# A change to a kernel

A Trainium2 kernel in raw Bass. Each change is traced through the code before it is run; then its result is given, and at the end why.

## The inputs

From the reference program:

~~~python
D_MODEL = 1024
BATCH = 1
SEQ = 512
DEPTH = 2
DEC_BATCH = 8
DEC_SEQ = 16
PAST_LEN = 128
CHUNK = 64
GROUP_W = D_MODEL // 4
HEAD_DIM = 64
N_HEADS_G = GROUP_W // HEAD_DIM
POOL_WINDOWS = (2, 4, 8, 16)
POOL_GW = GROUP_W // len(POOL_WINDOWS)
POOL_STATE = max(POOL_WINDOWS) - 1
CONV_W = 3
RWKV_DECAY_RANK = 32
RWKV_A_RANK = 32
RWKV_GATE_RANK = 64
RWKV_IN = 3 * GROUP_W + RWKV_DECAY_RANK + RWKV_A_RANK + RWKV_GATE_RANK
RWKV_SPLITS = (GROUP_W, 2 * GROUP_W, 3 * GROUP_W, 3 * GROUP_W + RWKV_DECAY_RANK,
               3 * GROUP_W + RWKV_DECAY_RANK + RWKV_A_RANK)
POOL_IN = GROUP_W
CONV_IN = 3 * GROUP_W
SB_IN = 3 * GROUP_W
PROJ_IN = POOL_IN + RWKV_IN + CONV_IN + SB_IN
PROJ_SPLITS = (POOL_IN, POOL_IN + RWKV_IN, POOL_IN + RWKV_IN + CONV_IN)
D_FF = 256 * ((8 * D_MODEL // 3 + 255) // 256)
Q_BLOCK = 128
RMS_EPS = 1e-6
GN_EPS = 64e-5
kernel_name = 'hybrid_stream_encoder_step'
_drawn_inputs = setup_inputs
def setup_inputs(seed: int = 0) -> dict:
    key = jax.random.key(seed)
    kk = jax.random.split(key, 32)
    L, D, G, H, N = DEPTH, D_MODEL, GROUP_W, N_HEADS_G, HEAD_DIM
    def nrm(i, shape, s):
        return jax.random.normal(kk[i], shape, jnp.float32) * s
    return {
        'x_prompt': nrm(0, (BATCH, SEQ, D), 1.0),
        'x_sample': nrm(1, (DEC_BATCH, DEC_SEQ, D), 1.0),
        'cache_sb_k': nrm(2, (L, DEC_BATCH, PAST_LEN, H, N), 1.0),
        'cache_sb_v': nrm(3, (L, DEC_BATCH, PAST_LEN, H, N), 1.0),
        'state_wkv': nrm(4, (L, DEC_BATCH, H, N, N), 0.5),
        'state_shift': nrm(5, (L, DEC_BATCH, RWKV_IN), 1.0),
        'state_conv': nrm(6, (L, DEC_BATCH, CONV_W - 1, G), 1.0),
        'state_pool': nrm(7, (L, DEC_BATCH, POOL_STATE, G), 1.0),
        'norm_g': 1.0 + nrm(8, (L, 6, D), 0.05),
        'ffn_w_gate': nrm(9, (L, 2, D, D_FF), D ** -0.5),
        'ffn_w_up': nrm(10, (L, 2, D, D_FF), D ** -0.5),
        'ffn_w_down': nrm(11, (L, 2, D_FF, D), D_FF ** -0.5),
        'w_in': nrm(12, (L, D, PROJ_IN), D ** -0.5),
        'w_out': nrm(13, (L, D, D), D ** -0.5),
        'pool_w': nrm(14, (L, len(POOL_WINDOWS), POOL_GW, POOL_GW), POOL_GW ** -0.5),
        'pool_scale': 1.0 + nrm(15, (L, G), 0.1),
        'rwkv_mu': jax.random.uniform(kk[16], (L, RWKV_IN), jnp.float32),
        'rwkv_w0': jax.random.uniform(kk[17], (L, G), jnp.float32, -6.0, -1.0),
        'rwkv_w2': nrm(18, (L, RWKV_DECAY_RANK, G), 0.1),
        'rwkv_a0': nrm(19, (L, G), 0.1),
        'rwkv_a2': nrm(20, (L, RWKV_A_RANK, G), 0.1),
        'rwkv_g2': nrm(21, (L, RWKV_GATE_RANK, G), RWKV_GATE_RANK ** -0.5),
        'rwkv_k_k': 1.0 + nrm(22, (L, G), 0.1),
        'rwkv_k_a': 1.0 + nrm(23, (L, G), 0.1),
        'rwkv_r_k': nrm(24, (L, H, N), 0.1),
        'rwkv_ln_w': 1.0 + nrm(25, (L, G), 0.05),
        'rwkv_ln_b': nrm(26, (L, G), 0.02),
        'conv_w': nrm(27, (L, CONV_W, G), CONV_W ** -0.5),
    }
def setup_inputs(seed=0):
    import zlib
    import numpy as np
    out = dict(_drawn_inputs(seed))
    spreads = {}
    factors = {'rwkv_ln_w': 3.159, 'rwkv_ln_b': 7.579}
    for name, (base, spread) in spreads.items():
        noise = np.random.default_rng([zlib.crc32(name.encode()), seed]).standard_normal(out[name].shape)
        drawn = base * np.exp(spread * noise) if base else spread * noise
        out[name] = __import__('jax').numpy.asarray(drawn.astype(out[name].dtype))
    for name, factor in factors.items():
        out[name] = (out[name] * factor).astype(out[name].dtype)
    return out
~~~

## The kernel

This version passes the check below. Parts that the changes do not touch are left out, as marked.

~~~python
import math
from contextlib import ExitStack
import concourse.bass as bass
from concourse import mybir
from concourse.alu_op_type import AluOpType as ALU
F32 = mybir.dt.float32
F32R = mybir.dt.float32r
ACT = mybir.ActivationFunctionType
P = 128
DEPTH, D, TP, NSTR, TS, PAST = 2, 1024, 512, 8, 16, 128
T = TP + NSTR * TS
TT = T // P
# ... lines 13 to 23 left out
RC = RWKV_IN // P
# ... lines 25 to 27 left out
NSLOT = 4
# ... lines 29 to 112 left out
            done += within + behind
            yield p, k, steps[:within], steps[within:]
# ... lines 115 to 125 stand in the diff
        "tails_ready", "tails_out", "pool_in", "v_out", "masks_cast", "attn_split",
        "centred", "inverse_rows", "sample_centred", "sample_states", "yr_ready", "sample_inverse_rows", "sample_yr_ready", "mixed"),
}
STEP_OF = {name: (group, k) for group, names in STEPS.items() for k, name in enumerate(names)}
def nth(l, name):
    group, k = STEP_OF[name]
    return l * len(STEPS[group]) + k + 1
def build(nc, io):
    es = ExitStack()
    with es:
        sems = {}
        def sem(name):
            name = STEP_OF[name][0] if name in STEP_OF else name
            if name not in sems:
                sems[name] = es.enter_context(nc.semaphore(name))
            return sems[name]
# ... lines 142 to 144 left out
        WHI = [sb(f"w_hi{s}", [P, SLOTS, P], F32R) for s in range(NSLOT)]
        WLO, RAW = [], []
        for s in range(NSLOT):
# ... lines 148 to 152 left out
        EXPS = sb("exps", [P, 3, GC, 2 * P], stack=scope)
        scope.close()
        SCR = sb("scratch", [P, 2, T])
        ACC = sb("square_sums", [P, T])
# ... lines 157 to 166 left out
        Y = sb("y", [P, DC, T], stack=scope)
# ... lines 168 to 185 left out
        RULE_ROWS = sb("rule_rows", [P, 2 * TT, G], stack=scope)
# ... lines 187 to 220 left out
        YM = sb("y_mixer", [P, DC, T], stack=scope)
# ... lines 222 to 227 left out
        XS = sb("xs", [P, RC, T], stack=mix)
# ... lines 229 to 276 left out
        def pset(q):
            return PSF[:, q * 1024 + 128:q * 1024 + 128 + T]
# ... lines 279 to 294 left out
        def chunk(c):
            return H[:, c, 0, :], H[:, c, 1, :]
# ... lines 297 to 311 left out
        def weight_slots(n, c):
            return [(ffn_block(*divmod(n, 2)) + 2 * c + q) % NSLOT for q in (0, 1)]
# ... lines 314 to 340 left out
            return ap.unsqueeze(1).broadcast_to([P, NH, CH])
        XSF = XS[:].rearrange("p c t -> p (c t)")
        SNC = XSF[:, 4 * T:4 * T + NSTR * GC * HD].rearrange("p (b g n) -> p b g n", b=NSTR, g=GC)
        STC = BA[:].rearrange("p g t -> p (g t)")[:, 0:NSTR * GC * HD].rearrange("p (b g n) -> p b g n", b=NSTR, g=GC)
        NMU, NMK = [ap[:].rearrange("p g t -> p (g t)")[:, 0:NH * HSTR * HD].rearrange("p (h s n) -> p h s n", h=NH, s=HSTR) for ap in (KK, CS)]
        INV_ROWS = XSF[:, 0:TT * G]
        MEANS, SPREADS = [PS[:, 4:6, :], PS[:, 6, 0:GC * P].rearrange("p (g n) -> p g n", g=GC)], [PS[:, 4:6, :], PS[:, 7, 0:GC * P].rearrange("p (g n) -> p g n", g=GC)]
        PARTS = (slice(0, TP), slice(TP, T))
        TMP = [[PS[:, 6, 0:384], PS[:, 1, 0:384]], [PS[:, 6, 0:256], PS[:, 6, 256:512]]]
        POST_SUMS = [PS[:, 4, 0:3], PS[:, 7, 256:258]]
        POST_SPREAD = [PS[:, 5, 0:384], PS[:, 7, 0:256]]
        PRE_SUMS = [PS[:, 0, 0:3], PS[:, 5, 256:258]]
# ... lines 353 to 371 left out
        def out_block(l):
            return in_block(l) + NW
# ... lines 374 to 377 left out
        def pair_blocks(n, i, c):
            return [i + ((ffn_block(*divmod(n, 2)) + 2 * c + q) // NSLOT + 1) for q in (0, 1)]
        def tile_end(e, m):
            l, s = divmod(e, 3)
            return out_block(l) + m if s == 1 else down_block(l, s // 2, m, len(DOWN_CUTS) - 1)
        def late_tiles(e):
# ... lines 384 to 389 stand in the diff
            return e // 3 * 4 + (0, 1, 3)[e % 3] + i + 1
        def copies_before(e):
            return e // 3 * 17 + (0, 6, 11)[e % 3]
# ... lines 393 to 402 left out
        def _(sp):
            def load_block(b, src, n=SLOTS, later=0):
                s, u = b % NSLOT, b // NSLOT
# ... lines 406 to 413 left out
            def load_ffn(l, f):
                for i in range(1, WINO_FROM // 2 + 1):
                    load_pair(l, f, i)
                with sp.Fori(WINO_FROM // 2 + 1, FT // 2) as i:
                    for q in (1, 0, 3, 2):
                        b = ffn_block(l, f) + q
                        s, u = b % NSLOT, b // NSLOT
# ... lines 421 to 436 left out
            for l in range(DEPTH):
# ... lines 438 to 460 left out
                for m in range(2):
                    load_block(out_block(l) + m, w_out_v[l, :, :, m * P:(m + 1) * P])
# ... lines 463 to 469 left out
                load_block(out_block(l) + 2, w_out_v[l, :, :, 2 * P:3 * P])
# ... lines 471 to 474 left out
                load_block(out_block(l) + 3, w_out_v[l, :, :, 3 * P:4 * P])
# ... lines 476 to 480 left out
                sp.wait_ge(sem("lo_split"), l + 1)
                sp.dma_start(MASKS[:], io["consts"][:, MASKS_AT:NCON]).then_inc(sem("masks_loaded"), 16)
                sp.wait_ge(sem("values_turned"), nth(l, "values_turned"))
# ... lines 484 to 487 left out
                load_block(out_block(l) + 4, w_out_v[l, :, :, 4 * P:5 * P])
# ... lines 489 to 495 left out
                for m in range(5, DC):
                    load_block(out_block(l) + m, w_out_v[l, :, :, m * P:(m + 1) * P])
# ... lines 498 to 511 left out
        def _(pool):
            def low(b, n=SLOTS, later=0):
                s, u = b % NSLOT, b // NSLOT
                pool.wait_ge(sem(f"hi_ready{s}"), u + 1 + later)
                nc.gpsimd.tensor_tensor(WLO[s][:, 0:n], RAW[s][:, 0:n], WHI[s][:, 0:n].bitcast(F32), ALU.subtract).then_inc(sem(f"lo_ready{s}"), 1)
            def add_squares(p, g, k):
                pool.wait_ge(sem(f"squares{g}"), p * DC + k + 1)
                nc.gpsimd.tensor_tensor(ACC[:, GROUPS[g]], ACC[:, GROUPS[g]], SQ[:, k - 1, GROUPS[g]], ALU.add)
# ... lines 520 to 555 left out
            for l in range(DEPTH):
# ... lines 557 to 561 left out
                low(out_block(l) + 3)
# ... lines 563 to 571 left out
                pool.wait_ge(sem("values_out"), nth(l, "values_out"))
# ... lines 573 to 575 left out
                for m in range(4, DC):
                    low(out_block(l) + m)
# ... lines 578 to 580 left out
        def _(act):
            A = nc.scalar.activation
            def round_weights(b, n=SLOTS, later=0):
                s, u = b % NSLOT, b // NSLOT
# ... lines 585 to 591 left out
            def after_use(b):
                act.wait_ge(sem(f"block_used{b % NSLOT}"), b // NSLOT + 1)
# ... lines 594 to 598 left out
            def x_square(p, g, k):
                c = DC - 1 - k
                A(SQ[:, k - 1, GROUPS[g]] if k else ACC[:, GROUPS[g]], XT[:, c, GROUPS[g]], ACT.Square).then_inc(sem(f"squares{g}"), 1)
# ... lines 602 to 673 left out
            def y_square(e, m):
                act.wait_ge(sem("y_copied"), copies_before(e) + m + 1)
                if m >= 2:
                    act.wait_ge(sem("y_added"), adds_before(e) + m - 1)
                A(SGB if m else ACC[:], (YM if e % 3 == 1 else Y)[:, m, :], ACT.Square).then_inc(sem("y_squares"), 1)
# ... lines 679 to 772 left out
            for l in range(DEPTH):
                for name, (r, n) in VEC.items():
# ... lines 775 to 777 left out
                    elif name == "r_k":
# ... lines 779 to 782 left out
            for l in range(DEPTH):
# ... lines 784 to 789 left out
                A(XS[0:32, 6, :], XS[0:32, 6, :], ACT.Tanh)
                A(XS[64:128, 6, :], XS[64:128, 6, :], ACT.Sigmoid)
                act.drain().then_inc(sem("gates_ready"), 1)
                for t in range(4, NW):
                    if t < NW - 1:
                        round_weights(in_block(l) + t + 3)
                    if t == DECAY_AT:
                        act.wait_ge(sem("decay_in"), nth(l, "decay_in"))
                        for o in range(GC):
                            A(CS[:, o, :], pset(2 + o), ACT.Sigmoid, bias=vec(l, "w0", o))
                        act.drain().then_inc(sem("decay_ready"), 1)
                    if t == A_AT:
                        act.wait_ge(sem("a_in"), nth(l, "a_in"))
                        for o in range(GC):
                            A(BA[:, o, :], pset(2 + o), ACT.Sigmoid, bias=vec(l, "a0", o))
                        act.drain().then_inc(sem("a_ready"), 1)
                    if t == GATE_AT:
                        act.wait_ge(sem("gate_in"), nth(l, "gate_in"))
                        for o in range(GC):
                            A(GA[:, o, :], pset(2 + o), ACT.Copy)
# ... lines 810 to 813 left out
                    if t == POOL_AT:
                        act.wait_ge(sem("conv_ready"), nth(l, "conv_ready"))
                        act.wait_ge(sem("pool_out"), nth(l, "pool_out"))
                        for g in range(GC):
                            A(CV[:, 2 + g, :], pset(2 + g), ACT.Copy, scale=vec(l, "pool_scale", g))
# ... lines 819 to 860 left out
                for it in range(UNITS):
# ... lines 862 to 875 left out
                    if it == UNITS - 2:
                        act.wait_ge(sem("attn_done"), l * UNITS + 2 * GC)
                        A(attn_rows(1, 0), PROMPT_OUT[1], ACT.Copy).then_inc(sem("attn_late_hi"), 1)
                act.wait_ge(sem("attn_done"), (l + 1) * UNITS)
                A(H[:, 6:8, 0, TP:T], SAMPLE_OUT, ACT.Copy).then_inc(sem("attn_sample_hi"), 1)
                A(attn_rows(0, 0), PROMPT_OUT[0], ACT.Copy).then_inc(sem("attn_hi"), 1)
                act.wait_ge(sem("values_turned"), nth(l, "values_turned"))
                A(RULE_ROWS[:, 0:4].rearrange("p t n -> p (t n)"), PSF[:, 0:4 * G], ACT.Copy)
                A(RULE_ROWS[:, 8], PSF[:, 4 * G:5 * G], ACT.Copy)
                act.drain().then_inc(sem("values_out"), 1)
                round_weights(in_block(l) + NW + 2)
                round_weights(out_block(l) + 3)
                def intra(p, k, within):
# ... lines 889 to 903 left out
                    if p == 2 and update and v == 0:
                        act.wait_ge(sem("stateT_in"), nth(l, "stateT_in"))
                        A(STC.rearrange("p b g n -> p (b g n)"), PSF[:, 6 * 512:8 * 512], ACT.Copy).then_inc(sem("stateT_out"), 1)
                    if p == 2 and update and v == 1:
                        act.wait_ge(sem("state_rhs_in"), nth(l, "state_rhs_in"))
                        A(TOK[:, 1, 0, :].rearrange("p (g c n) -> p c g n", g=GC, c=NCH), PS[:, 6:8, 0:P].rearrange("p c (g n) -> p c g n", g=GC), ACT.Copy).then_inc(sem("state_rhs_out"), 1)
                    if not update:
# ... lines 911 to 916 stand in the diff
                        exps(p + 1)
                def chain(t, c, part):
# ... lines 919 to 934 left out
                act.wait_ge(sem("var_in"), nth(l, "var_in"))
                A(HCOLS[:, 0:PT * NH], PS[:, 7, 0:PT * NH], ACT.Sqrt, bias=EPSC[:, 2:3], scale=1.0 / HD).then_inc(sem("var_root"), 1)
                act.wait_ge(sem("sample_var_in"), nth(l, "sample_var_in"))
                A(HCOLS[:, PT * NH:], PS[:, 6, G:G + NH], ACT.Sqrt, bias=EPSC[:, 2:3], scale=1.0 / HD).then_inc(sem("sample_var_root"), 1)
# ... lines 939 to 946 left out
                for m in range(5):
                    if m:
                        round_weights(out_block(l) + m + 3)
# ... lines 950 to 959 left out
        def _(dve):
            V = nc.vector
            fence = dve.drain
            def diagonal(g):
# ... lines 964 to 966 left out
                return V.tensor_tensor(ACC[:, GROUPS[g]].rearrange("p (i n) -> p i n", i=n), IDENT.unsqueeze(1).broadcast_to([P, n, P]),
                                       GCOLS[g].unsqueeze(2).broadcast_to([P, n, P]), ALU.mult)
            def y_add(g):
                V.tensor_tensor(ACC[:, GROUPS[g]], ACC[:, GROUPS[g]], SCR[:, 0, GROUPS[g]], ALU.add)
            def after_use(b):
                dve.wait_ge(sem(f"block_used{b % NSLOT}"), b // NSLOT + 1)
            def y_tiles(e):
                Yb = YM if e % 3 == 1 else Y
                for m in range(late_tiles(e)[0]):
# ... lines 976 to 982 stand in the diff
                        fence().then_inc(sem("y_added"), 1)
            def cross(p):
# ... lines 985 to 987 left out
                Yb = YM if s0 == 1 else Y
                def late(i, g):
# ... lines 990 to 994 left out
                    V.tensor_copy(Yb[:, m, GROUPS[g]], psetg(late_set(m), g)).then_inc(sem(f"late_copied{g}"), 1)
# ... lines 996 to 1001 left out
                def spread_y(g, k, n):
                    c = DC - 1 - k
                    V.tensor_tensor(TMP[g][n], Yb[:, c, GROUPS[g]], POST_SPREAD[g], ALU.mult)
                def add_x(g, k, n):
                    c = DC - 1 - k
                    V.scalar_tensor_tensor(out=XT[:, c, GROUPS[g]], in0=TMP[g][n], scalar=vec(l0, "norm_g", (2 * s0 + 1) * DC + c),
                                           in1=XT[:, c, GROUPS[g]], op0=ALU.mult, op1=ALU.add).then_inc(sem(f"x_ready{g}"), 1)
# ... lines 1009 to 1029 left out
                def rstd_kept(g):
                    dve.wait_ge(sem(f"norm_spread{g}"), 2 * p + 1)
                    V.tensor_copy(ACC[:, GROUPS[g]].rearrange("p (i n) -> p i n", n=P), PRE_SPREAD[g])
                if p:
# ... lines 1034 to 1037 left out
                    V.tensor_copy(Yb[:, DC - 1, GROUPS[0]], psetg(1, 0))
                    post_rstd(0)
                    late(0, 1)
                if p == 3 * DEPTH:
# ... lines 1042 to 1046 left out
                    for k in range(DC):
                        c = DC - 1 - k
                        V.scalar_tensor_tensor(out=Yb[:, c, GROUPS[1]], in0=Yb[:, c, GROUPS[1]], scalar=vec(l0, "norm_g", (2 * s0 + 1) * DC + c),
# ... lines 1050 to 1077 left out
            def gate_up(n, b0, j):
                for k, (dst, name) in enumerate(((SGB, "gate_scaled"), (HB, "up_scaled"))):
                    after_use(b0 + 2 * j + k)
                    V.tensor_tensor(dst, pset(2 * (j % 2) + k), ACC[:], ALU.mult).then_inc(sem(name), 1)
# ... lines 1082 to 1086 left out
            def token_sums(n, l, f):
# ... lines 1088 to 1095 left out
                for c in range(KHALF):
                    V.scalar_tensor_tensor(out=TURNED_RAW[:, SECOND, c, 1, :], in0=XT[:, c, EARLY], scalar=g[c], in1=TBANKS[:, c], op0=ALU.mult, op1=ALU.add)
# ... lines 1098 to 1143 left out
            def second_sum(n, i, c):
# ... lines 1145 to 1147 left out
                V.tensor_tensor(U2S[:], bank(c, B_), P1S[:], ALU.add).then_inc(sem("u2_kept"), 1)
            def third_sum(n, i, c):
                k = pair_count(n, i, c) + 1
                dve.wait_ge(sem("p7_in"), k)
                V.tensor_tensor(U3S[:], bank(c, B_), P1S[:], ALU.add)
                fence()
                V.tensor_tensor(bank(c, B_), bank(c, C_), U3S[:], ALU.add).then_inc(sem("c22_made"), 1)
            def up_out(n, i, c):
                dve.wait_ge(sem(f"block_used{weight_slots(n, c)[1]}"), pair_blocks(n, i, c)[1])
                V.tensor_tensor(bank(c, D_), bank(c, D_), U3S[:], ALU.add)
                fence()
                V.tensor_tensor(by_half(HB), two_banks(c, D_), by_half(ACC[:]), ALU.mult)
                fence().then_inc(sem("up_scaled"), 1)
            def gate_sum(n, i, c):
                dve.wait_ge(sem("p3_in"), pair_count(n, i, c) + 1)
                V.tensor_tensor(bank(c, C_), bank(c, C_), U2S[:], ALU.add)
            def gate_out(n, i, c):
                fence()
                dve.wait_ge(sem(f"block_used{weight_slots(n, c)[0]}"), pair_blocks(n, i, c)[0])
                V.tensor_tensor(two_banks(c, A_), two_banks(c, A_), by_half(ACC[:]), ALU.mult)
# ... lines 1168 to 1216 left out
            def vecs_out(l):
# ... lines 1218 to 1220 left out
                V.tensor_scalar(KA1S[l][:], LVS[l][:, VEC["k_a"][0]:VEC["k_a"][0] + GC], -1.0, 1.0, ALU.mult, ALU.add)
# ... lines 1222 to 1233 left out
            for l in range(DEPTH):
# ... lines 1235 to 1237 left out
                def u_evac(t):
                    w, q = W_TILES[t], t if t < 4 else t % 2
                    after_use(in_block(l) + t)
                    src = pset(q)
                    if w in W_RWKV or w in W_POOL:
                        c, pre = (w - GC, 1) if w in W_RWKV else (w, POOL_ST)
                        dp, ds = (RWP, RWS) if w in W_RWKV else (PBP, PBS)
                        V.tensor_tensor(dp[:, c, pre:pre + TP], src[:, 0:TP], ACC[:, 0:TP], ALU.mult)
                        V.tensor_tensor(ds[:, c, :, pre:], by_stream(src[:, TP:T]), by_stream(ACC[:, TP:T]), ALU.mult).then_inc(sem("u_out"), 1)
                    else:
                        dst = SBQ[:, w - SB_FIRST, :] if w in W_SB else CV[:, w - W_CONV[0], :]
                        V.tensor_tensor(dst, src, ACC[:], ALU.mult).then_inc(sem("u_out"), 1)
                def token_shift(t):
                    c = W_RWKV[t] - GC
                    xp, xs = XS[:, c, 0:TP], XS[:, c, TP:T].rearrange("p (b t) -> p b t", b=NSTR)
# ... lines 1253 to 1255 left out
                    V.scalar_tensor_tensor(out=xp, in0=xp, scalar=vec(l, "mu", c), in1=RWP[:, c, 1:1 + TP], op0=ALU.mult, op1=ALU.add)
                    V.scalar_tensor_tensor(out=xs, in0=xs, scalar=vec(l, "mu", c), in1=RWS[:, c, :, 1:1 + TS], op0=ALU.mult, op1=ALU.add)
                R_, K_, V_ = XS[:, 0:2, :], XS[:, 2:4, :], XS[:, 4:6, :]
# ... lines 1259 to 1277 left out
                for g in range(GC):
                    V.tensor_scalar(KK[:, g, :], XS[:, 2 + g, :], vec(l, "k_k", g), None, ALU.mult)
# ... lines 1280 to 1295 left out
                for g in range(GC):
                    V.tensor_tensor_scan(CS[:, g, :], RESET, CSP[:, g, :], 0.0, ALU.mult, ALU.add)
# ... lines 1298 to 1301 left out
                for g in range(GC):
                    V.tensor_scalar(BV[:, g, :], BA[:, g, :], vec(l, "k_a", g), KA1S[l][:, g:g + 1], ALU.mult, ALU.add)
# ... lines 1304 to 1330 left out
                for g in range(GC):
                    yp, ys = CV[:, 2 + g, 0:TP], CV[:, 2 + g, TP:T].rearrange("p (b t) -> p b t", b=NSTR)
                    for w in range(CONV_W):
# ... lines 1334 to 1338 left out
                        else:
                            V.scalar_tensor_tensor(out=yp, in0=zp, scalar=wv, in1=yp, op0=ALU.mult, op1=ALU.add)
                            V.scalar_tensor_tensor(out=ys, in0=zs, scalar=wv, in1=ys, op0=ALU.mult, op1=ALU.add)
# ... lines 1342 to 1362 left out
                for g in range(GC):
# ... lines 1364 to 1366 left out
                    for d, b, lo in steps:
                        at += d
                        V.tensor_tensor(bufs[b][0][lo:, at:], src[0][lo:, at:], src[0][lo:, at - d:NP - d], ALU.add)
                        V.tensor_tensor(bufs[b][1][lo:, :, at:], src[1][lo:, :, at:], src[1][lo:, :, at - d:NSX - d], ALU.add)
# ... lines 1371 to 1425 left out
                for u in range(UNITS):
# ... lines 1427 to 1441 left out
                    if u == UNITS - 2:
                        dve.wait_ge(sem("pool_hi"), nth(l, "pool_hi"))
                        V.tensor_tensor(H[:, 0:2, 1, :], CV[:, 2:4, :], H[:, 0:2, 0, :].bitcast(F32), ALU.subtract)
                        fence().then_inc(sem("lo_split"), 1)
                operands(0)
                dve.wait_ge(sem("attn_late_hi"), nth(l, "attn_late_hi"))
# ... lines 1448 to 1451 left out
                dve.wait_ge(sem("attn_sample_hi"), nth(l, "attn_sample_hi"))
                V.tensor_tensor(H[:, 6:8, 1, TP:T], SAMPLE_OUT, H[:, 6:8, 0, TP:T].bitcast(F32), ALU.subtract)
                dve.wait_ge(sem("attn_hi"), nth(l, "attn_hi"))
# ... lines 1455 to 1457 left out
                def intra(p, k, within):
# ... lines 1459 to 1486 left out
                    if not update:
                        for step in within:
                            chain(*step)
                        if p == 2 and v < GC:
                            V.scalar_tensor_tensor(out=BV[:, v, :], in0=BV[:, v, :], scalar=vec(l, "ln_b", v), in1=GA[:, v, :], op0=ALU.add, op1=ALU.mult)
# ... lines 1492 to 1504 left out
                def chain(t, c, part):
                    m, r = t * NCH + c, slice(CH * c, CH * c + CH)
                    if part == 0:
                        dve.wait_ge(sem("rhs_in"), l * (CHUNKS + 1) + m + 1)
                        V.tensor_tensor(RH[r, :].rearrange("p (g e n) -> p e g n", g=GC, e=2), PS[r, 0:2, 0:P].rearrange("p e (g n) -> p e g n", g=GC),
                                        mv_rows(t)[r, :].rearrange("p (g e n) -> p e g n", g=GC, e=2), ALU.add).then_inc(sem("rhs_ready"), 1)
                    if part == 2:
                        dve.wait_ge(sem("state_in"), l * CHUNKS + m + 1)
                        for g in range(GC):
                            V.scalar_tensor_tensor(out=ST[:, g, :], in0=PS[:, 1, P + g * CH:P + (g + 1) * CH], scalar=PCP[:, g, m:m + 1],
                                                   in1=SD[:, g, :], op0=ALU.mult, op1=ALU.add)
# ... lines 1516 to 1527 left out
                V.tensor_tensor(RH[:], PS[:, 0, 0:G], mv_rows(PT), ALU.add).then_inc(sem("rhs_ready"), 1)
                dve.wait_ge(sem("state_rhs_in"), nth(l, "state_rhs_in"))
                V.tensor_tensor(STC, STC, PCX[:].rearrange("p g b -> p b g").unsqueeze(3).broadcast_to([P, NSTR, GC, HD]), ALU.mult)
                def centre(ts, mean):
                    V.scalar_tensor_tensor(out=CSP[:, :, ts], in0=mean, scalar=-1.0 / HD, in1=CSP[:, :, ts], op0=ALU.mult, op1=ALU.add)
# ... lines 1533 to 1541 left out
                def normed(ts, spread):
                    V.tensor_tensor(SCR[:, :, ts], spread, CSP[:, :, ts], ALU.mult)
                    fence()
                    V.tensor_tensor(SCR[:, :, ts], SCR[:, :, ts], BV[:, :, ts], ALU.add)
                    return fence()
                dve.wait_ge(sem("mean_in"), nth(l, "mean_in"))
# ... lines 1548 to 1552 left out
                dve.wait_ge(sem("var_root"), nth(l, "var_root"))
                invert(slice(0, PT * NH)).then_inc(sem("inverse_rows"), 1)
                dve.wait_ge(sem("sample_mean_in"), nth(l, "sample_mean_in"))
# ... lines 1556 to 1558 left out
                for c in range(NCH):
                    sv = STC[:, c * HSTR:(c + 1) * HSTR]
                    V.tensor_tensor(sv, sv, PS[:, 2 + c, :].rearrange("p (g b n) -> p b g n", g=GC, b=HSTR), ALU.add)
                fence().then_inc(sem("sample_states"), 1)
                dve.wait_ge(sem("inverse_spread"), nth(l, "inverse_spread"))
                normed(PARTS[0], SPREADS[0]).then_inc(sem("yr_ready"), 1)
                dve.wait_ge(sem("sample_var_root"), nth(l, "sample_var_root"))
# ... lines 1566 to 1577 left out
        def _(pe):
# ... lines 1579 to 1581 left out
            def busy(bank, n):
                for _ in range(n):
                    MM(PS[:, bank, 0:2 * P], IDENT, CONS[:, 0:2 * P], start=True, stop=True, skip_group_check=True)
# ... lines 1585 to 1590 left out
            def products(q, s, slot, mov, first, last):
                for g in (0, 1):
                    end = product(q, s, slot, mov, g, first, last)
                return end
            def block_ready(b, later=0):
                pe.wait_ge(sem(f"lo_ready{b % NSLOT}"), b // NSLOT + 1 + later)
            def used(end, b):
                end.then_inc(sem(f"block_used{b % NSLOT}"), 1)
# ... lines 1599 to 1603 left out
            def post_sums(e, g):
                pe.wait_ge(sem(f"y7_squares{g}"), e + 1)
                token_sums(POST_SUMS[g], g, (ACC, SGB)).then_inc(sem(f"norm_sums{g}"), 1)
            def post_spread(e, g):
                pe.wait_ge(sem(f"norm_diag{g}"), 2 * e + 2)
                MM(POST_SPREAD[g], ONES, ACC[:, GROUPS[g]], start=True, stop=True).then_inc(sem(f"norm_spread{g}"), 1)
            def pre_sums(p, g):
                pe.wait_ge(sem(f"squares_summed{g}"), (p + 1) * (DC - 1))
                token_sums(PRE_SUMS[g], g, (ACC,)).then_inc(sem(f"norm_sums{g}"), 1)
            def pre_spread(p, g):
                pe.wait_ge(sem(f"norm_diag{g}"), 2 * p + 1)
                for n, i in enumerate(GROUP_TILES[g]):
                    end = MM(PRE_SPREAD[g][:, n, :], ONES, ACC[:, i * P:(i + 1) * P], start=True, stop=True, skip_group_check=True)
                end.then_inc(sem(f"norm_spread{g}"), 1)
            def cross(p):
                e, b0 = p - 1, first_block(p)
                def part(g, q, k, w, j):
                    c = DC - 1 - k
                    return MM(psetg(q, g), (WHI, WLO)[w][(b0 + q) % NSLOT][:, c, :], H[:, c, j, GROUPS[g]],
                              start=k == 0 and w == 0 and j == 0, stop=k == DC - 1 and j == 1)
                def high_ready(q):
                    pe.wait_ge(sem(f"hi_ready{(b0 + q) % NSLOT}"), (b0 + q) // NSLOT + 1)
# ... lines 1626 to 1629 left out
                block_ready(b0)
# ... lines 1631 to 1644 left out
                block_ready(b0 + 1)
# ... lines 1646 to 1652 left out
                block_ready(b0 + 2)
# ... lines 1654 to 1671 left out
                block_ready(b0 + 3)
                for c in range(DC):
                    end = products(3, (b0 + 3) % NSLOT, c, chunk(c), c == 0, c == DC - 1)
# ... lines 1675 to 1681 left out
            def whole(q, b, later=0):
                block_ready(b, later)
                for c in range(DC):
                    end = products(q, b % NSLOT, c, chunk(c), c == 0, c == DC - 1)
                used(end, b)
# ... lines 1687 to 1715 left out
            def ffn(l, f):
                n, e, b0 = l * 2 + f, l * 3 + 2 * f, ffn_block(l, f)
                for j in range(2, WINO_FROM):
# ... lines 1719 to 1722 left out
                    whole(2 * (j % 2), b0 + 2 * j)
                    whole(2 * (j % 2) + 1, b0 + 2 * j + 1)
# ... lines 1725 to 1729 left out
                for m in range(DC - 2):
                    pe.wait_ge(sem("up_scaled"), n * FT + FT - 1)
                    if m >= 2:
                        pe.wait_ge(sem("y_copied"), copies_before(e) + m - 1)
                    for b, (r0, r1) in enumerate(DOWN_CUTS):
                        blk = down_block(l, f, m, b)
                        block_ready(blk)
                        for r in range(r0, r1):
                            if m == 0:
                                pe.wait_ge(sem("hidden_split"), n * FT + r + 1)
                            end = products(m % 2, blk % NSLOT, r - r0, hidden_row(r), r == 0, r == FT - 1)
                        used(end, blk)
                def part(m, b, g):
                    blk, (r0, r1) = down_block(l, f, m, b), DOWN_CUTS[b]
                    for r in range(r0, r1):
                        yield r, product(m % 2, blk % NSLOT, r - r0, hidden_row(r), g, r == 0, r == FT - 1)
                m, last = DC - 2, len(DOWN_CUTS) - 1
                pe.wait_ge(sem("y_copied"), copies_before(e) + m - 1)
                for b in range(last):
                    blk = down_block(l, f, m, b)
                    block_ready(blk)
                    for r in range(*DOWN_CUTS[b]):
                        end = products(m % 2, blk % NSLOT, r - DOWN_CUTS[b][0], hidden_row(r), r == 0, False)
                    used(end, blk)
                block_ready(down_block(l, f, m, last))
# ... lines 1755 to 1757 left out
                pe.wait_ge(sem("y_copied"), copies_before(e) + m)
                for b in range(len(DOWN_CUTS)):
                    block_ready(down_block(l, f, m + 1, b))
# ... lines 1761 to 1789 left out
            for l in range(DEPTH):
# ... lines 1791 to 1793 left out
                def rank_product(lo, hi):
                    for o in range(GC):
                        for g in (0, 1):
                            end = MM(psetg(2 + o, g), SMALLW[lo:hi, o * P:(o + 1) * P], XS[lo:hi, 6, GROUPS[g]], start=True, stop=True)
# ... lines 1798 to 1812 left out
                for t in range(4, NW - 1):
# ... lines 1814 to 1816 left out
                    if t == V_AT:
                        block_ready(in_block(l) + t)
                        for c in range(DC):
# ... lines 1820 to 1826 left out
                            end = products(t % 2, (in_block(l) + t) % NSLOT, c, chunk(c), c == 0, c == DC - 1)
                        used(end, in_block(l) + t)
                    else:
                        whole(t % 2, in_block(l) + t)
# ... lines 1831 to 1878 left out
                def scores(u):
# ... lines 1880 to 1892 left out
                    if u >= 4:
                        busy(z, 1)
# ... lines 1895 to 1960 left out
                block_ready(in_block(l) + t)
                pe.wait_ge(sem("u_out"), l * NW + t - 1)
                order = (2, 3, 6, 7, 0, 1, 4, 5)
                for c in order:
# ... lines 1965 to 1968 left out
                    end = products(t % 2, (in_block(l) + t) % NSLOT, c, chunk(c), c == order[0], c == order[-1])
# ... lines 1970 to 1972 left out
                for it in range(UNITS + 1):
# ... lines 1974 to 1979 left out
                    if it == UNITS - 2:
                        pe.wait_ge(sem("sig_ready"), (l + 1) * UNITS)
                        for i in range(TT):
                            for g in range(GC):
                                at = (i * GC + g) * P
                                end = turn(PSF[:, at:at + P], XS[:, 4 + g, i * P:(i + 1) * P])
                        end.then_inc(sem("values_turned"), 1)
# ... lines 1987 to 1995 left out
                busy(4, 4)
                pe.wait_ge(sem("attn_split"), nth(l, "attn_split"))
                def places(p, t, c):
                    at = (0 if t == PT else t % 2 * P) + c * CH
# ... lines 2000 to 2005 stand in the diff
                    if a == 0:
                        pe.wait_ge(sem("operands"), l * len(PAIRS) + p + 1)
                        if p:
                            pe.wait_ge(sem("mv_out"), q)
                    else:
                        if p:
                            busy(3, 3)
# ... lines 2013 to 2027 left out
                            at = G + g * CH
                            end = MM(PS[half(c), 6 + e, at:at + CH], AR[half(e), g, 0, places(p, t, c)], BK[half(e), 0, g, places(p, t, c)], start=True, stop=True)
# ... lines 2030 to 2036 stand in the diff
                        for g in range(GC):
                            for e in range(2):
                                at = 6 * 512 + (b * GC + g) * HD
                                end = MM(PSF[half(e), at:at + HD], SNC[half(e), b, g, :], IDENT[half(e), half(e)], start=True, stop=True)
                    end.then_inc(sem("stateT_in"), 1)
                def state_products():
                    AR = ARS[2]
                    pe.wait_ge(sem("stateT_out"), nth(l, "stateT_out"))
# ... lines 2045 to 2050 left out
                    end.then_inc(sem("state_rhs_in"), 1)
                def kappa_values():
                    pe.wait_ge(sem("state_rhs_in"), nth(l, "state_rhs_in"))
                    pe.wait_ge(sem("state_rhs_out"), nth(l, "state_rhs_out"))
# ... lines 2055 to 2059 left out
                def intra(p, k, within):
# ... lines 2061 to 2067 left out
                    if not update:
                        if v == 0:
                            if p == 2:
                                pe.wait_ge(sem("yr_out"), l * (CHUNKS + 1) + NCH * 2)
                            if p:
                                busy(3, 2)
# ... lines 2074 to 2079 stand in the diff
                            for j in range(NH):
                                for c in (0, 1):
                                    end = MM(PS[half(c), 4 + 2 * a, j * CH:(j + 1) * CH], NT[half(c), v % 2, a, j, :], X[half(c), a, j, :], start=True, stop=True)
# ... lines 2083 to 2088 left out
                    for a, t in lanes:
# ... lines 2090 to 2101 left out
                        if v + 1 == LEVELS[p]:
                            if t == 0:
                                pe.wait_ge(sem("values_out"), nth(l, "values_out"))
# ... lines 2105 to 2110 left out
                def chain(t, c, part):
                    m, r, slot, p = t * NCH + c, half(c), t % 4, t // 2
                    n = l * (CHUNKS + 1) + m
                    AR = ARS[p]
                    if part == 0:
                        if m:
# ... lines 2117 to 2122 stand in the diff
                            end = MM(PS[r, e, g * CH:(g + 1) * CH], AR[pr, g, 0, places(p, t, c)], ST[pr, g, :], start=True, stop=True)
                        end.then_inc(sem("rhs_in"), 1)
                        for h, g, e, hc, pr in heads():
# ... lines 2126 to 2146 left out
                            end = MM(PS[pr, 2 + c, g * CH:(g + 1) * CH], NU[r, hc], LR[r, slot, e * GC + g, :], start=False, stop=True, skip_group_check=True)
                        end.then_inc(sem("yr_in"), 1)
                for p, k, within, steps in rule_slots():
# ... lines 2150 to 2160 stand in the diff
                pe.wait_ge(sem("yr_out"), l * (CHUNKS + 1) + CHUNKS)
                pe.wait_ge(sem("mv_out"), (l + 1) * TT)
                for g in range(GC):
                    end = MM(PS[:, 4 + g, :], HEADS, CSP[:, g, 0:TP], start=True, stop=True)
                end.then_inc(sem("mean_in"), 1)
# ... lines 2166 to 2172 left out
                for c in (0, 1):
                    for h, g, e, hc, pr in heads():
# ... lines 2175 to 2183 stand in the diff
                    for g in range(GC):
                        at = i * NH + g * 2
                        end = MM(PS[:, 7, at:at + 2], SCR[:, g, i * P:(i + 1) * P], HEADS[:, 0:P:HD], start=True, stop=True)
                end.then_inc(sem("var_in"), 1)
                for g in range(GC):
                    end = MM(PS[:, 6, g * P:(g + 1) * P], HEADS, CSP[:, g, TP:T], start=True, stop=True)
                end.then_inc(sem("sample_mean_in"), 1)
# ... lines 2191 to 2198 left out
                pe.wait_ge(sem("inverse_rows"), nth(l, "inverse_rows"))
                for g in range(GC):
# ... lines 2201 to 2226 stand in the diff
                            at = 6 * 512 + (b * GC + g) * HD
                            end = MM(PSF[half(e), at:at + HD], STC[half(e), b, g, :], IDENT[half(e), half(e)], start=True, stop=True)
                end.then_inc(sem("sample_state_in"), 1)
# ... lines 2230 to 2239 stand in the diff
                        pe.wait_ge(sem("y_copied"), copies_before(e) + (5 if m == 6 else 4))
                    block_ready(b0 + m)
                    for c in range(DC):
                        end = product(late_set(m), (b0 + m) % NSLOT, c, chunk(c), 0, c == 0, c == DC - 1)
                    end.then_inc(sem("first_group"), 1)
                for m in (5, 6, 7):
                    for c in range(DC):
                        end = product(late_set(m), (b0 + m) % NSLOT, c, chunk(c), 1, c == 0, c == DC - 1)
# ... lines 2248 to 2307 left out
~~~

## The check

Each version is built for the chip and then run in the instruction-level simulator with its race detector on. The run must end, and the outputs must be finite and agree with the reference within bounds. A version can fail by a data race, a semaphore race, a deadlock, NaN or inf, wrong values, a read of memory that it has not written, or a refusal by the build. The simulator fills memory that was never written with NaN and refuses most reads of bytes that still belong to an earlier tile.

## Change 1, to the kernel above

~~~diff
--- before.py
+++ after.py
@@ -115,11 +115,11 @@
 STEPS = {
     "tensor_steps": (
         "state_turned", "decay_in", "a_in", "gate_in", "kk_summed", "bonus_summed", "tails_turned", "v_turned", "pool_out", "k_turned",
-        "values_turned", "stateT_in", "state_rhs_in", "mean_in", "var_in", "sample_mean_in", "inverse_spread",
+        "values_turned", "out_part_in", "stateT_in", "state_rhs_in", "mean_in", "var_in", "sample_mean_in", "inverse_spread",
         "sample_var_in", "sample_inverse_spread", "sample_state_in", "prompt_state_in"),
     "scalar_steps": (
         "gates_ready", "decay_ready", "a_ready", "gate_ready", "kk_root", "pool_scaled", "k_out", "conv_hi", "pool_hi",
-        "attn_late_hi", "attn_sample_hi", "attn_hi", "values_out", "stateT_out", "state_rhs_out", "var_root", "sample_var_root",
+        "attn_late_hi", "attn_sample_hi", "attn_hi", "values_out", "out_part_kept", "stateT_out", "state_rhs_out", "var_root", "sample_var_root",
         "yr_hi", "sample_yr_hi", "sample_state_out", "prompt_state_out"),
     "vector_steps": (
         "poolw_zeroed", "state_placed", "ranks_shifted", "kk_squares", "bonus_in", "bonus_out", "conv_ready",
@@ -384,6 +384,8 @@
             return (5, 6) if e % 3 == 1 else (6,)
         def late_set(m):
             return 3 if m == 5 else m % 2
+        def out_set(m):
+            return (2, 0, 1, 0, 1)[m]
         def first_groups(e, i):
             return e // 3 * 7 + (0, 2, 5)[e % 3] + i + 1
         def late_count(e, i):
@@ -911,6 +913,9 @@
                         for a, t in lanes:
                             act.wait_ge(sem(f"t1_in{a}"), lane_count(l, p, a, PROMPT_LEVELS, SAMPLE_LEVELS) + v + 1)
                             A(T1[:, a].rearrange("p j n -> p (j n)"), PS[:, 4 + 2 * a, 0:G], ACT.Copy).then_inc(sem(f"t1_out{a}"), 1)
+                        if p == 0 and v == 1:
+                            act.wait_ge(sem("out_part_in"), nth(l, "out_part_in"))
+                            A(ACC[:], pset(0), ACT.Copy).then_inc(sem("out_part_kept"), 1)
                         for step in within:
                             chain(*step)
                     elif v == 0 and p + 1 < len(PAIRS):
@@ -976,7 +981,12 @@
                     after_use(tile_end(e, m))
                     if e % 3 == 1 and m == 4:
                         dve.wait_ge(sem("wkv_stored"), (e // 3 + 1) * 5 * 16)
-                    V.tensor_copy(Yb[:, m, :], pset(m % 2)).then_inc(sem("y_copied"), 1)
+                    if e % 3 != 1:
+                        V.tensor_copy(Yb[:, m, :], pset(m % 2)).then_inc(sem("y_copied"), 1)
+                    elif m == 0:
+                        V.tensor_tensor(Yb[:, m, :], pset(out_set(m)), ACC[:], ALU.add).then_inc(sem("y_copied"), 1)
+                    else:
+                        V.tensor_copy(Yb[:, m, :], pset(out_set(m))).then_inc(sem("y_copied"), 1)
                     if m:
                         dve.wait_ge(sem("y_squares"), copies_before(e) + m + 1)
                         V.tensor_tensor(ACC[:], ACC[:], SGB, ALU.add)
@@ -2000,6 +2010,12 @@
                     return slice(at, at + CH)
                 def half(c):
                     return slice(CH * c, CH * c + CH)
+                b0 = out_block(l)
+                rule_rows, others = (2, 3), (0, 1, 4, 5, 6, 7)
+                def out_chunks(q, m, cs):
+                    for c in cs:
+                        end = products(q, (b0 + m) % NSLOT, c, chunk(c), c == others[0], m == 0 and c == others[-1])
+                    return end
                 CORNERS = ((0, 0), (1, 1), (0, 1), (1, 0))
                 def scores(p, a, t):
                     q = l * TT + t
@@ -2030,7 +2046,9 @@
                     end.then_inc(sem("scores_in"), 1)
                     if p == 0:
                         pe.wait_ge(sem("values_out"), nth(l, "values_out"))
-                        busy(1, 4)
+                        pe.wait_ge(sem("lo_split"), l + 1)
+                        block_ready(b0)
+                        out_chunks(0, 0, others[2 * a:2 + 3 * a])
                 def states_turned():
                     pe.wait_ge(sem("wkv_loaded"), (l + 1) * 4 * 16)
                     for b in range(NSTR):
@@ -2074,6 +2092,8 @@
                             pe.wait_ge(sem("scores_copied"), l * TT + lanes[-1][1] + 1)
                             pe.wait_ge(sem("rows_ready"), l * TT + lanes[-1][1] + 1)
                         else:
+                            if p == 0 and v == 1:
+                                out_chunks(0, 0, others[5:]).then_inc(sem("out_part_in"), 1)
                             pe.wait_ge(sem("blocks_ready"), block_count(l, p) + v)
                         for a, t in lanes:
                             pe.wait_ge(sem(f"inv_ready{a}"), lane_count(l, p, a, PROMPT_LEVELS, SAMPLE_LEVELS) + v + 1)
@@ -2117,6 +2137,7 @@
                             pe.wait_ge(sem("state_ready"), l * CHUNKS + m)
                         else:
                             pe.wait_ge(sem("attn_split"), nth(l, "attn_split"))
+                            pe.wait_ge(sem("out_part_kept"), nth(l, "out_part_kept"))
                         if m >= 2:
                             pe.wait_ge(sem("yr_out"), n - 1)
                         for h, g, e, hc, pr in heads():
@@ -2150,11 +2171,6 @@
                     intra(p, k, within)
                     for t, c, part in steps:
                         chain(t, c, part)
-                b0 = out_block(l)
-                rule_rows, others = (2, 3), (0, 1, 4, 5, 6, 7)
-                def out_chunks(m, cs):
-                    for c in cs:
-                        products(m, (b0 + m) % NSLOT, c, chunk(c), c == others[0], False)
                 for g in range(GC):
                     end = turn(PS[:, 0, g * P:(g + 1) * P], TOK[:, 1, 0, g * P:(g + 1) * P])
                 end.then_inc(sem("rhs_in"), 1)
@@ -2175,9 +2191,8 @@
                         at = P + g * CH
                         end = MM(PS[pr, 6 + c, at:at + CH], NU[half(c), hc], LR[half(c), 0, e * GC + g, :], start=False, stop=True, skip_group_check=True)
                 end.then_inc(sem("yr_in"), 1)
-                pe.wait_ge(sem("lo_split"), l + 1)
-                block_ready(b0)
-                out_chunks(0, others[:3])
+                block_ready(b0 + 1)
+                out_chunks(0, 1, others[:3])
                 pe.wait_ge(sem("centred"), nth(l, "centred"))
                 pe.wait_ge(sem("yr_out"), (l + 1) * (CHUNKS + 1))
                 for i in range(PT):
@@ -2201,26 +2216,28 @@
                     for i in range(PT):
                         end = turn(PS[:, 4 + g, i * P:(i + 1) * P], INV_ROWS[:, i * G + g * P:i * G + (g + 1) * P])
                 end.then_inc(sem("inverse_spread"), 1)
-                out_chunks(0, others[3:4])
+                out_chunks(0, 1, others[3:4])
                 pe.wait_ge(sem("sample_centred"), nth(l, "sample_centred"))
                 for g in range(GC):
                     at = G + g * 2
                     end = MM(PS[:, 6, at:at + 2], SCR[:, g, TP:T], HEADS[:, 0:P:HD], start=True, stop=True)
                 end.then_inc(sem("sample_var_in"), 1)
-                out_chunks(0, others[4:])
+                out_chunks(0, 1, others[4:])
                 pe.wait_ge(sem("sample_states"), nth(l, "sample_states"))
-                block_ready(b0 + 1)
-                out_chunks(1, others[:2])
+                block_ready(b0 + 2)
+                out_chunks(1, 2, others[:2])
                 pe.wait_ge(sem("sample_inverse_rows"), nth(l, "sample_inverse_rows"))
                 for g in range(GC):
                     end = turn(PS[:, 7, g * P:(g + 1) * P], INV_ROWS[:, PT * G + g * P:PT * G + (g + 1) * P])
                 end.then_inc(sem("sample_inverse_spread"), 1)
-                out_chunks(1, others[2:])
+                out_chunks(1, 2, others[2:])
                 pe.wait_ge(sem("mixed"), nth(l, "mixed"))
-                for m in (0, 1):
+                for m in (0, 1, 2):
                     for c in rule_rows:
-                        end = products(m, (b0 + m) % NSLOT, c, chunk(c), False, c == rule_rows[-1])
+                        end = products(out_set(m), (b0 + m) % NSLOT, c, chunk(c), m == 0 and c == rule_rows[0], c == rule_rows[-1])
                     used(end, b0 + m)
+                e = l * 3 + 1
+                pe.wait_ge(sem("y_copied"), copies_before(e) + 1)
                 for b in range(NSTR):
                     for g in range(GC):
                         for e in range(2):
@@ -2230,10 +2247,9 @@
                 for g in range(GC):
                     end = turn(PS[0:CH, 5, g * P:(g + 1) * P], ST[:, g, :])
                 end.then_inc(sem("prompt_state_in"), 1)
-                e = l * 3 + 1
-                for m in range(2, 5):
+                for m in (3, 4):
                     pe.wait_ge(sem("y_copied"), copies_before(e) + m - 1)
-                    whole(m % 2, b0 + m)
+                    whole(out_set(m), b0 + m)
                 pe.wait_ge(sem("sample_state_out"), nth(l, "sample_state_out"))
                 for m in (5, 6, 7):
                     if m > 5:
~~~

### Trace

1. Hunks in order.
 - STEPS: adds "out_part_in" after "values_turned" and "out_part_kept" after "values_out".
 - `out_set(m)`: (2, 0, 1, 0, 1).
 - ACT intra: at p 0, v 1, copies `pset(0)` to `ACC`.
 - DVE `y_tiles`: for e % 3 == 1 reads `pset(out_set(m))`, adding `ACC` at m 0.
 - PE: `b0`, `others` and `out_chunks(q, m, cs)` are defined earlier.
 - PE scores, p 0: `busy(1, 4)` becomes waits on `lo_split` and `block_ready(b0)`, then chunks into set 0.
 - PE intra, p 0, v 1: last chunk, increments `out_part_in`.
 - PE chain, m 0: waits on `out_part_kept`.
 - Later PE: old definitions removed; set 0 takes block 1, set 1 takes block 2; rule rows for m 0, 1, 2.
 - PE tail: `e = l * 3 + 1` and a `y_copied` wait move ahead of the state turns; the final loop becomes m 3, 4.

2. Do the shared step counts keep their order? A group is one semaphore, and `nth` gives `l * len + k + 1`. PE increments `values_turned` in the attention units, `out_part_in` at p 0, v 1, and `stateT_in` for use at p 2. ACT increments `values_out`, then `out_part_kept` at p 0, then `stateT_out` under `if p == 2`. The list order matches on the printed lines, and every wait goes through `nth`, so the longer lists renumber all of them together.

3. Does the early product cover each chunk once? `others[2 * a:2 + 3 * a]` is others[0:2] = (0, 1) for a 0 and others[2:5] = (4, 5, 6) for a 1; `others[5:]` is (7). The start flag falls on chunk 0 and the stop on chunk 7. Chunks 2 and 3 follow as `rule_rows` in set 2 with their own start at c 2 and stop at c 3. All eight are present after `pset(out_set(m)) + ACC`.

4. Banks of the early product: `pset(0)` is PSF columns 128 to 767, so bank 0 from 128 and bank 1 up to 255. The turned values held columns 0 to 1279, which ACT reads before `values_out`; PE waits `values_out` before the chunks. The chunks read H 0, 1 after `lo_split`, and H 6, 7 after the printed wait on `attn_split`. The first chain write to banks 0 and 1 is held by `pe.wait_ge(sem("out_part_kept"), ...)` at m 0. Some writes of scores and of the mv product are left out, so their banks stay unverified.

5. Can PE and ACT block each other there? PE increments `out_part_in` at v 1 before its own later waits of that level. ACT waits for `t1_in` of that level, then for `out_part_in`, which PE has already issued. The chain for m 0 needs `out_part_kept`, a wait that asks nothing of a later PE step on the printed lines. No cycle appears.

6. Is `ACC` safe between the copy and its use? Its last printed mixer reads are the `u_evac` multiplies, ahead of `attn_split` in the DVE stream, and PE passes `attn_split` before producing `out_part_in`. DVE reads it at m 0 after `after_use(tile_end(e, m))`; that PE increment follows PE's wait on `out_part_kept`. ACT overwrites it in `y_square(e, 0)` only after `y_copied` reaches copies_before + 1, which is incremented by the very add that reads `ACC`. The operands, one PSUM tensor and one SBUF tensor, are legal for VectorE: the Trainium skill's PSUM page allows at most one tensor input from PSUM.

7. Set 2 is columns 2176 to 2815: bank 4 from 128 and bank 5 up to 255. `SPREADS[0]` used banks 4 and 5, and its reader finishes before `mixed`. The later prompt turn writes `PS[0:CH, 5, ...]`, so m 0 must have been evacuated; the new wait `copies_before(e) + 1` supplies that, with e = l * 3 + 1 at that point. In layer 1, e = 4, copies_before = 17 + 6 = 23, and the wait is for 24. This closes.

8. What value has `e` after that wait? The next lines are `for b in range(NSTR):`, `for g in range(GC):`, `for e in range(2):`, in the same function body. The loop rebinds `e`, leaving 1. The old `e = l * 3 + 1` after the turns has been removed, and the printed lines from there to `for m in (3, 4):` set `e` nowhere.
 - Layer 0: l * 3 + 1 = 1, so the value happens to be right. m 3 waits for 6 + 2 = 8 and m 4 for 9.
 - Layer 1: `e` should be 4. m 3 should wait for 23 + 2 = 25 and m 4 for 26; the code waits for 8 and 9. The count already reached 24 at the wait in step 7, so both pass at once.

9. Does something else order m 3 in layer 1? `whole(out_set(3), b0 + 3)` writes set 0, banks 0 and 1. DVE's `V.tensor_copy(Yb[:, m, :], pset(out_set(m)))` for m 1 reads the same columns, and increments `y_copied` to 25 when done. PE has only seen 24, from m 0. `block_ready(b0 + 3)` depends on `round_weights(out_block(l) + 3)`, issued by ACT straight after `values_out`, long before. The state turns between wait only on work already passed. So the write of m 3 has no ordering after the read of m 1.

10. m 4 into set 1 against the copy of m 2 has the same gap. ACT's `round_weights` for b0 + 4 sits in its m loop at m 1; the lines beside it are left out, and it is not needed for m 3. The m 5 to 7 loop's `copies_before(e) + (5 if m == 6 else 4)` is stale as well. Could the stale count deadlock instead? It is lower than the right one, so it only releases early.

11. Is the overlap more than a matter of timing? The Trainium skill says that TensorE writing and VectorE reading one bank and quadrant at once raises a collision, and that engines are unsynchronised unless a semaphore orders them. PE's short turns run beside a full 640-column copy, and the race detector judges ordering, so the missing wait counts even where the timing is kind.

12. Weighing: slots, step order and the `ACC` handover hold on the printed lines. The rebinding of `e` leaves layer 1's write of set 0 unordered against the VectorE copy of tile 1, on every schedule. Wrong sums could follow, but the detector should report the PSUM access first. The forecast is a data race in the second layer.

Verdict before the run: it fails with a data race (chance of passing: 4 in 100).

### Result

The version read memory that it had not written, or went out of bounds.

~~~text
RuntimeError: Attempt to read data for sbuf tensor exps (id: 19) accessed memory that's potentially conflicting with
  - square_sums (line 143, 
~~~

## Trying a fix

The message, cut after "line 143,", says that a read of `exps` met bytes belonging to `square_sums`, which is `ACC`. `EXPS` is allocated, `scope.close()` releases its space, and `SCR` and `ACC` follow, so they can share bytes. Step 6 overlooked that. At p 0, v 1 the added ACT line copies `pset(0)` into `ACC`, while the planes made by `exps(p + 1)` are still to be read. The repair needs 640 kept columns outside that space. `XS[:, 6, :]` has its last printed reads in `rank_product`, before `gate_in`; `SNC` and `INV_ROWS` end below it. The stale `e` of step 8 is a second fault and needs `l * 3 + 1` restored after the turns, before every later use.

~~~diff
--- before.py
+++ after.py
@@ -916,5 +916,5 @@
                         if p == 0 and v == 1:
                             act.wait_ge(sem("out_part_in"), nth(l, "out_part_in"))
-                            A(ACC[:], pset(0), ACT.Copy).then_inc(sem("out_part_kept"), 1)
+                            A(XS[:, 6, :], pset(0), ACT.Copy).then_inc(sem("out_part_kept"), 1)
                         for step in within:
                             chain(*step)
@@ -985,5 +985,5 @@
                         V.tensor_copy(Yb[:, m, :], pset(m % 2)).then_inc(sem("y_copied"), 1)
                     elif m == 0:
-                        V.tensor_tensor(Yb[:, m, :], pset(out_set(m)), ACC[:], ALU.add).then_inc(sem("y_copied"), 1)
+                        V.tensor_tensor(Yb[:, m, :], pset(out_set(m)), XS[:, 6, :], ALU.add).then_inc(sem("y_copied"), 1)
                     else:
                         V.tensor_copy(Yb[:, m, :], pset(out_set(m))).then_inc(sem("y_copied"), 1)
@@ -2248,4 +2248,5 @@
                     end = turn(PS[0:CH, 5, g * P:(g + 1) * P], ST[:, g, :])
                 end.then_inc(sem("prompt_state_in"), 1)
+                e = l * 3 + 1
                 for m in (3, 4):
                     pe.wait_ge(sem("y_copied"), copies_before(e) + m - 1)
~~~

The kept product no longer touches `EXPS`, and ACT has waited for `gate_in` before it overwrites chunk 6 of `XS`. Restoring `e` gives layer 1 the counts 25 and 26; the wait for m 6 covers both reused sets. The space total and the semaphore counts stay as they are. The risks are a left-out use of chunk 6, an overlap with `YM`, and left-out PSUM writes between the early chunks. A pass is more likely than not. Chance of passing: 72 in 100.

The patched version passed the check.

The passing check confirms the new place for the kept product together with the restored `e`; neither hunk was run alone, and nothing ran on a chip. The patch cures the fault and gives up no part of the change. That chunk 6 of `XS` was free rested partly on left-out lines. One place deserves tidying: m 6 waits for five copies where `out_set` needs four, and m 7 the reverse; their order makes this safe.

## Why change 1 failed

The deciding rule is the checker's refusal of bytes that belong to another tensor, joined to the code's scoped allocation. Before the change the two users were kept apart in time: the printed mixer uses of `ACC` lie in `u_evac`, before the rule, and after the rule in the y squares. A chip would be harmed too, since the product overwrites real exponentials.

The trace in hindsight. Step 6 went wrong. It looked only for accesses under the name `ACC` and assumed that the buffer owned its bytes. The allocation lines showed that they might be shared, and `exps(p + 1)` that exponentials outlive pair 0. The question was open, and the step closed it.

Steps 8 and 9 hold, and so does step 10 for m 4, though no run showed the wrong `e`: the simulator stopped on the exponentials first. In step 10 the loop over m 5 to 7 is called stale only through `e`; the patched version restores `e` before that loop too. Step 12 repeats the error of step 6 where it says that the `ACC` handover holds. It also wrongly ranked the stale `e` first: the `ACC` copy is reached in layer 0's pair 0, long before layer 1's tail.

To carry over. When a change parks data in an existing buffer at a new time, look up where that buffer was allocated and list the tensors that may share its bytes: those of a scope closed before it and, if its own scope closes, those allocated afterwards. For each that overlaps it, check that nothing it holds is still to be read once the data is parked, and that it is not written before the last read of the parked data.
